# A change to a kernel

A Trainium2 kernel in raw Bass. Each change is traced through the code before it is run; then its result is given, and at the end why.

## The inputs

From the reference program:

~~~python
D_MODEL = 1024
BATCH = 1
SEQ = 2048
DEPTH = 1
HEAD_DIM = 64
MIX_WIDTH = D_MODEL
RWKV_WIDTH = MIX_WIDTH // 2
ATTN_WIDTH = MIX_WIDTH - RWKV_WIDTH
RWKV_HEADS = RWKV_WIDTH // HEAD_DIM
ATTN_Q_HEADS = ATTN_WIDTH // HEAD_DIM
ATTN_KV_HEADS = 2
ATTN_GROUP = ATTN_Q_HEADS // ATTN_KV_HEADS
DECAY_LORA = 64
ICLR_LORA = 64
GATE_LORA = 128
N_DIRS = 2
WINDOW = 128
BLOCK = 128
REL_BUCKETS = 32
REL_MAX_DIST = 128
D_FF = ((8 * D_MODEL // 3 + 127) // 128) * 128
CONV_WIDTH = 3
NORM_EPS = 1e-6
LNX_EPS = 64e-5
RWKV_SPLITS = [RWKV_WIDTH, 2 * RWKV_WIDTH, 3 * RWKV_WIDTH,
               3 * RWKV_WIDTH + DECAY_LORA, 3 * RWKV_WIDTH + DECAY_LORA + ICLR_LORA]
RWKV_COLS = 3 * RWKV_WIDTH + DECAY_LORA + ICLR_LORA + GATE_LORA
KV_COLS = ATTN_KV_HEADS * HEAD_DIM
ATTN_COLS = ATTN_WIDTH + 2 * KV_COLS
N_IN = RWKV_COLS + ATTN_COLS
kernel_name = "hybrid_rwkv7_swa_convglu_encoder"
_drawn_inputs = setup_inputs
def setup_inputs(seed: int = 0) -> dict:
    key = jax.random.key(seed)
    ks = jax.random.split(key, 26)
    L, C = DEPTH, RWKV_WIDTH
    nrm = lambda k, shape, s: jax.random.normal(k, shape, jnp.float32) * s
    return {
        "x": nrm(ks[0], (BATCH, SEQ, D_MODEL), 1.0),
        "g_mix": 1.0 + nrm(ks[1], (L, D_MODEL), 0.02),
        "w_in": nrm(ks[2], (L, D_MODEL, N_IN), D_MODEL ** -0.5),
        "mu_prev": jax.random.uniform(ks[3], (L, RWKV_COLS), jnp.float32, 0.0, 0.5),
        "mu_next": jax.random.uniform(ks[4], (L, RWKV_COLS), jnp.float32, 0.0, 0.5),
        "w0": jax.random.uniform(ks[5], (L, N_DIRS, C), jnp.float32, -6.5, -1.0),
        "w2": nrm(ks[6], (L, N_DIRS, DECAY_LORA, C), 0.1),
        "a0": nrm(ks[7], (L, N_DIRS, C), 0.3),
        "a2": nrm(ks[8], (L, N_DIRS, ICLR_LORA, C), 0.5 * ICLR_LORA ** -0.5),
        "g2": nrm(ks[9], (L, GATE_LORA, C), GATE_LORA ** -0.5),
        "k_k": 0.85 + nrm(ks[10], (L, C), 0.05),
        "k_a": 1.0 + nrm(ks[11], (L, C), 0.05),
        "r_k": nrm(ks[12], (L, RWKV_HEADS, HEAD_DIM), 0.1),
        "lnx_w": 1.0 + nrm(ks[13], (L, C), 0.02),
        "lnx_b": nrm(ks[14], (L, C), 0.01),
        "q_gain": 1.0 + nrm(ks[15], (L, HEAD_DIM), 0.02),
        "k_gain": 1.0 + nrm(ks[16], (L, HEAD_DIM), 0.02),
        "rel_bias": nrm(ks[17], (REL_BUCKETS, ATTN_Q_HEADS), 0.3),
        "sink": nrm(ks[18], (L, ATTN_Q_HEADS), 0.5),
        "w_out": nrm(ks[19], (L, MIX_WIDTH, D_MODEL), MIX_WIDTH ** -0.5),
        "g_ffn": 1.0 + nrm(ks[20], (L, D_MODEL), 0.02),
        "w_up": nrm(ks[21], (L, D_MODEL, 2 * D_FF), D_MODEL ** -0.5),
        "conv_w": nrm(ks[22], (L, CONV_WIDTH, 2 * D_FF), CONV_WIDTH ** -0.5),
        "conv_b": nrm(ks[23], (L, 2 * D_FF), 0.01),
        "w_down": nrm(ks[24], (L, D_FF, D_MODEL), D_FF ** -0.5),
    }
def setup_inputs(seed=0):
    import zlib
    import numpy as np
    out = dict(_drawn_inputs(seed))
    spreads = {}
    factors = {'g_mix': 3.504,
     'w2': 4.276,
     'lnx_w': 28.062,
     'lnx_b': 60.821,
     'q_gain': 8.0,
     'k_gain': 8.0,
     'rel_bias': 7.87,
     'sink': 8.0,
     'g_ffn': 12.647,
     'conv_b': 24.917}
    for name, (base, spread) in spreads.items():
        noise = np.random.default_rng([zlib.crc32(name.encode()), seed]).standard_normal(out[name].shape)
        drawn = base * np.exp(spread * noise) if base else spread * noise
        out[name] = __import__('jax').numpy.asarray(drawn.astype(out[name].dtype))
    for name, factor in factors.items():
        out[name] = (out[name] * factor).astype(out[name].dtype)
    return out
~~~

## The kernel

This version passes the check below. Parts that the changes do not touch are left out, as marked.

~~~python
from contextlib import ExitStack
import numpy as np
import concourse.bass as bass
from concourse import mybir
ALU = mybir.AluOpType
ACT = mybir.ActivationFunctionType
AX_X = mybir.AxisListType.X
F32 = mybir.dt.float32
F32R = mybir.dt.float32r
P = 128
T = 2048
DM = 1024
# ... lines 13 to 15 left out
HD = 64
RW = 512
RU = RW // P
R_TILES = 14
AH = 8
L = 64
NCH = T // L
# ... lines 23 to 58 left out
def semaphores(nc, ctx, phase, names):
    return {n: ctx.enter_context(nc.semaphore(f"{phase}_{n}")) for n in names}
# ... lines 61 to 73 left out
def load_bias(K, sp, loaded, parts):
    rows = K.bias_rows
    for a in parts:
        src = bass.AP(rows.tensor, P - 1 + a * (512 - STEP), [[511, STEP], [BIAS_COPIES * 512, AH], [1, 3 * P]])
        sp.dma_start(K.bias[a * STEP:(a + 1) * STEP], src).then_inc(loaded, 16)
def load_q(K, sp, b, loaded):
    half = AH // 2
    for j in range(2):
        rows = slice(HD * j, HD * j + HD)
        sp.dma_start(K.q[rows, b % 2, half * j:half * j + half],
                     K.q_dram[rows, :, b * P:(b + 1) * P]).then_inc(loaded, 16)
def first_block(nc, K):
# ... lines 86 to 92 left out
    with ExitStack() as ctx:
        sb = lambda n, s, t=F32: ctx.enter_context(nc.sbuf_tensor("first_" + n, s, t))
        ps = lambda n, s: ctx.enter_context(nc.psum_tensor("first_" + n, s, F32))
        S = semaphores(nc, ctx, "first", [
            "const_in", "rb_in", "ones_set", "bias_row", "bias_copied", "bias_out", "gained"]
            + [f"x_in{k}" for k in range(KD)] + ["q_saved0", "q_saved1", "q_in", "bias_in"]
            + ["x_squared", "x_added", "x_summed", "x_rooted", "x_inverted", "scaled", "high", "low",
               "w_in0", "w_in1", "w_hi", "w_lo", "projected", "copied", "squared", "summed", "rooted", "inverted", "normed",
               "turned", "v_copied"])
# ... lines 102 to 124 left out
        def done(eng, name, n):
            if n > 0:
                eng.wait_ge(S[name], n)
# ... lines 128 to 130 left out
        with nc.Block() as block:
            @block.sync
            def _(sp):
# ... lines 134 to 150 left out
                sp.dma_start(K.bias_rows, row.unsqueeze(1).to_broadcast([AH, BIAS_COPIES, 512])).then_inc(
# ... lines 152 to 176 left out
            def _(pe):
# ... lines 178 to 192 left out
                def turn_v(g):
# ... lines 194 to 196 left out
                    for t in range(NT // P):
                        mm = pe.transpose(p_v[:, n % 2, t * P:(t + 1) * P], raw[:, g % 2, t * P:(t + 1) * P],
                                          K.const("ident"))
                    mm.then_inc(S["turned"], 1)
                def body(g, n, m):
# ... lines 202 to 205 left out
                    for k in range(KD):
                        if m == 0:
                            done(pe, "low", n * KD + k + 1)
                        mm = product(pe, p_proj[:, g % 2], w_hi[:, g % 2, k], w_lo[:, g % 2, k],
                                     K.h_hi[:, k, toks(n)], K.h_lo[:, k, toks(n)], k == 0, k == KD - 1)
                    mm.then_inc(S["projected"], 1)
# ... lines 212 to 372 left out
def attention_block(nc, K):
    HH = AH // 2
    HW = HH // 2
# ... lines 376 to 380 left out
    with ExitStack() as ctx:
        sb = lambda n, s: ctx.enter_context(nc.sbuf_tensor("attention_" + n, s, F32))
        ps = lambda n, s: ctx.enter_context(nc.psum_tensor("attention_" + n, s, F32))
        S = semaphores(nc, ctx, "attention", [
            "q_in0", "q_in1", "w_in", "w_hi", "w_lo", "sink_set", "end_sink", "scored", "biased", "exped", "inverted",
            "scaled_pool", "scaled_dve", "turned", "copied_even", "copied_odd", "weighed", "out_copied",
            "out_saved0", "out_saved1"])
# ... lines 388 to 399 left out
        def rows(j):
# ... lines 401 to 405 left out
        def done(eng, name, n):
            if n > 0:
                eng.wait_ge(S[name], n)
# ... lines 409 to 422 left out
        with nc.Block() as block:
            @block.sync
            def _(sp):
# ... lines 426 to 428 left out
                for b in range(NB):
# ... lines 430 to 434 left out
                    for s in range(2):
                        sp.wait_ge(S["out_copied"], 2 * b + s + 1)
                        for odd in range(2):
                            for j in range(2):
                                to = K.attn_out[rows(odd), 2 * j + s, b * P:(b + 1) * P]
                                sp.dma_start(to, o_t[rows(j), b % 2, HW * s + odd]).then_inc(
# ... lines 441 to 444 left out
            def _(pe):
                def score(i, b, h):
# ... lines 447 to 452 left out
                    for i, b, h in items[i:i + 2]:
                        pe.matmul(p_s[:, i % 3, lo:hi], q[rows(i % 2), b % 2, h],
                                  K.k_t[rows(i % 2), b * P - P + lo:b * P - P + hi], start=True,
                                  stop=True).then_inc(S["scored"], 1)
                def turn(i, b, h):
# ... lines 458 to 460 left out
                    for c in range(lo // P, hi // P):
                        mm = pe.transpose(p_t[:, i % 3, c * P:(c + 1) * P],
                                          prob[:, i % PB, c * P:(c + 1) * P], ident)
                    mm.then_inc(S["turned"], 1)
                def weigh(i, b, h):
# ... lines 466 to 472 left out
                    for c in range(lo // P, hi // P):
                        for j in range(2):
                            mm = pe.matmul(p_o[rows(j), g % 2, 0:HW], K.v_tok[:, b - 1 + c, rows(j)],
                                           prob_t[:, g % 2, c, HW * j:HW * j + HW],
                                           start=(c == lo // P), stop=(c == hi // P - 1))
                    mm.then_inc(S["weighed"], 1)
# ... lines 479 to 562 left out
def rwkv_project_block(nc, K):
    RKV = 3 * RU
    with ExitStack() as ctx:
        sb = lambda n, s, t=F32: ctx.enter_context(nc.sbuf_tensor("rwkv_project_" + n, s, t))
        S = semaphores(nc, ctx, "rwkv_project", ["padded", "keep_a", "keep_set", "w_in", "w_hi", "w_lo"]
                       + [f"{n}{b}" for b in range(2)
                          for n in ("projected", "copied", "mixed0", "mixed1", "mixed2", "stored")]
                       + ["lora_copied", "lora_in", "w0_in"])
# ... lines 571 to 573 left out
        sb("ahead", [P, 3 * KD * P])
# ... lines 575 to 578 left out
        p_proj = ctx.enter_context(nc.psum_tensor("p_rwkv", [P, 2, TN, NT], F32))
# ... lines 580 to 582 left out
        with nc.Block() as block:
# ... lines 584 to 617 left out
            def _(pe):
                def tile(g, b, first, last):
                    pe.wait_ge(S["w_lo"], g * 2 + b + 1)
                    for n in range(TN):
# ... lines 622 to 624 left out
                        for k in range(KD):
                            mm = product(pe, p_proj[:, b, n], w_hi[b][:, k], w_lo[b][:, k],
                                         K.h_hi[:, k, toks], K.h_lo[:, k, toks], k == 0, k == KD - 1)
                        mm.then_inc(S[f"projected{b}"], 1)
# ... lines 629 to 696 left out
GATE = {n: slice(RU * j, RU * j + RU) for j, n in enumerate(GATES)}
def gates_block(nc, K):
# ... lines 699 to 706 left out
    with ExitStack() as ctx:
        sb = lambda n, s: ctx.enter_context(nc.sbuf_tensor("gates_" + n, s, F32))
        ps = lambda n, s: ctx.enter_context(nc.psum_tensor("gates_" + n, s, F32))
        S = semaphores(nc, ctx, "gates", [
            "tok_lora", "iclr_lora", "ss", "csum", "sig", "iclr", "sq", "log", "inv", "row", "kk", "b1",
            "ones", "less", "csum_out", "keep", "kd", "kn", "w_in", "k_in0", "k_in1", "saved0", "saved1"])
# ... lines 713 to 730 left out
        def done(eng, name, n):
            if n > 0:
                eng.wait_ge(S[name], n)
# ... lines 734 to 736 left out
        with nc.Block() as block:
# ... lines 738 to 786 left out
            def _(pe):
# ... lines 788 to 793 left out
                def running(g, n, i, d, t):
                    done(pe, "sig", g + 1)
                    done(pe, "csum_out", g - 1)
                    for u in range(RU):
                        mm = pe.matmul(p_csum[:, g % 2, u], sig[:, g % 2, u * P:(u + 1) * P], tri[:, d],
                                       start=True, stop=True)
                    mm.then_inc(S["csum"], 1)
                for g, (n, i, d, j) in enumerate(items):
# ... lines 802 to 818 left out
            def _(act):
# ... lines 820 to 830 left out
                for g, (n, i, d, j) in enumerate(items):
# ... lines 832 to 845 left out
            def _(pool):
                def raw(n):
                    pool.wait_ge(S[f"k_in{n % 2}"], 16 * (n // 2 + 1))
                    done(pool, "kn", n)
                    for u in range(RU):
                        op = nc.gpsimd.tensor_tensor(
                            by_chunk(kk[:, u]), keys[:, n % 2, :, u, :],
                            K.vec("k_k", u).unsqueeze(2).to_broadcast([P, CN, L]), ALU.mult)
# ... lines 854 to 857 left out
                for g, (n, i, d, u) in enumerate(items):
# ... lines 859 to 866 left out
            def _(dve):
# ... lines 868 to 893 left out
                for g, (n, i, d, u) in enumerate(items):
# ... lines 895 to 902 left out
                    nc.vector.tensor_scalar(keep[:, g % 2], iclr[:, g % IRING], K.vec("k_a", u), less[:, u:u + 1],
                                            ALU.mult, ALU.add).then_inc(S["keep"], 1)
                    times_k(g, n, i, d, u)
                    sums_out(g, n, i, d, u)
                    if g in UNIT_AT:
                        unit(UNIT_AT[g])
        end_phase(nc, S)
def recurrence_block(nc, K):
    LAG = 8
    RING = LAG + 1
    GROUP = 4
    NG = NCH // GROUP
    BL = 32
    PARTS = (0.31, 0.62, 0.93, 1.0)
    SLOTS = range(-LAG - 1, NCH)
    live = lambda c: 0 <= c < NCH
    TURNS = 3
    turns = lambda c: range(max(0, (c + LAG) * TURNS), min(NCH // 2, (c + LAG + 1) * TURNS))
    with ExitStack() as ctx:
        def sb(n, *s):
            return [ctx.enter_context(nc.sbuf_tensor(f"rec_{n}{d}", [P, *s], F32)) for d in range(2)]
        def one(n, *s):
            return ctx.enter_context(nc.sbuf_tensor("rec_" + n, [P, *s], F32))
        S = {}
        for n in ("in_even", "in_odd", "v_even", "v_odd", "y_even", "y_odd", "raw_even", "raw_odd", "kept_even",
# ... lines 928 to 934 stand in the diff
        INIT = 6 + 2 * 4
        inp = [K.inp[:, d] for d in range(2)]
        dec = sb("dec", RU, L + 2)
        grow = sb("grow", RU, L)
        ar = sb("ar", RING, RU, 2 * L)
        bt = sb("b", RING, RU, L)
# ... lines 941 to 948 stand in the diff
        xs = sb("xs", RU, L)
        stacked = sb("stacked", 2, RU, 2, L)
        H = sb("H", 2, RU, L)
        ys = sb("ys", 2, RU, L)
        Z = sb("Z", RU, L)
        side = sb("side", RU, L)
        low = sb("low", RU, L)
        E = one("E", 2 * GROUP * RU, BL)
        W = one("W", BL, BL)
        V = one("V", BL, BL)
        part = one("part", BL * BL // 4)
        upper = one("upper", 2 * GROUP * RU, BL)
        lower = one("lower", 2 * GROUP * RU, BL)
        mask_at, mask_cols = columns_at(MASK_COLS)
        masks = one("masks", mask_at["running0"][0])
        mask_of = lambda n: masks[:, mask_at[n][0]:mask_at[n][1]]
        bank = [[ctx.enter_context(nc.psum_tensor(f"rec_bank{j}{d}", [P, RU, P], F32)) for j in range(4)]
                for d in range(2)]
        over_units = lambda m: m.unsqueeze(1).to_broadcast([P, RU, m.shape[-1]])
        at_chunk = lambda c, d: c if d == 0 else NCH - 1 - c
        GROUPS = (("csum", "b1", "kd", "kk"), ("kk", "csum", "b1", "kd"))
        FIRST = (0, 3)
        def given(d, f, name):
            j = 4 if name == "r" else GROUPS[d].index(name)
            return inp[d][:, f % 2, RU * j:RU * j + RU]
        parity = lambda name, c: name + ("_odd" if c % 2 else "_even")
        problems = lambda c, d: slice((c % GROUP * 2 + d) * RU, (c % GROUP * 2 + d) * RU + RU)
        HALVES = [slice(0, 64), slice(64, 128)]
        DIRS = range(2)
        def done(eng, name, d, n):
            if n > 0:
                eng.wait_ge(S[name][d], n)
# ... lines 981 to 985 left out
        def solve(eng, ops, g, i):
# ... lines 987 to 995 left out
            for b in range(BL - 1):
# ... lines 997 to 1002 left out
                ops.tensor_tensor(product, W[:, below, b].unsqueeze(2).to_broadcast([P, n, b + 1]),
                   V[:, b, cols].unsqueeze(1).to_broadcast([P, n, b + 1]), ALU.mult).then_inc(
# ... lines 1005 to 1008 left out
        with nc.Block() as block:
            @block.sync
            def _(sp):
                gat_dram = K.gates.rearrange("c p m t -> p c (m t)")
                rkv_dram = K.rkv.rearrange("c p m t -> p c (m t)")
                def load(f):
                    for d in DIRS:
                        done(sp, "ar", d, f - 1)
# ... lines 1017 to 1030 left out
                def load_v(c):
                    for d in DIRS:
                        done(sp, "y", d, c - 1)
                        sp.dma_start(vtok[d][:, c % 2].rearrange("p m t -> p (m t)"),
                                     K.v_chunks[at_chunk(c, d)]).then_inc(S[parity("v", c)][d], 16)
                        for h in range(2):
                            sp.dma_start(stacked[d][HALVES[1 - h], c % 2, :, h], K.v_chunks[
                                at_chunk(c, d)][HALVES[h]].rearrange("p (m t) -> p m t", t=L)).then_inc(
# ... lines 1039 to 1045 left out
                def first_quarter():
                    chunks = slice(0, NCH // TN)
# ... lines 1048 to 1051 left out
                    for d in DIRS:
                        for name in ("ar", "b", "k", "dec", "grow"):
                            done(sp, name, d, NCH)
# ... lines 1055 to 1063 left out
                for c in SLOTS:
                    if c + LAG + 2 >= 2 and live(c + LAG + 2):
                        load(c + LAG + 2)
                    for r in turns(c):
                        if r + 2 < NCH // 2:
                            load_raw(r + 2)
                    if c == -1:
                        for d in DIRS:
                            for n in ("kept_even", "kept_odd"):
                                sp.wait_ge(S[n][d], 16 * (NCH // 4))
# ... lines 1074 to 1079 left out
                    if c == NCH - 8:
                        first_quarter()
                for d in DIRS:
                    for n in ("y_even", "y_odd"):
                        sp.wait_ge(S[n][d], 16 * (NCH // 2))
                sp.wait_ge(G["first_quarter_in"], 64)
            @block.tensor
            def _(pe):
                ident = K.const("ident")
                def pair(to, lhs, rhs, start=True, stop=True):
                    for rows in HALVES:
                        mm = pe.matmul(to[rows], lhs[rows], rhs[rows], start=start, stop=stop)
                    return mm
                def each(to, lhs, rhs):
                    for u in range(RU):
                        mm = pair(to[:, u], lhs[:, u], rhs[:, u])
                    return mm
                def turned(to, x):
                    for u in range(RU):
                        for rows in HALVES:
                            mm = pe.matmul(to[rows, u], x[rows, u], ident[rows, rows], start=True, stop=True)
                    return mm
                def x_part(c, d):
                    done(pe, "ak_masked", d, c + 1)
                    done(pe, parity("v", c), d, 48 * (c // 2 + 1))
                    done(pe, "h_added", d, c)
                    done(pe, "h_decayed", d, c)
                    to = bank[d][0][:, :, 0:L]
# ... lines 1108 to 1114 stand in the diff
                    done(pe, "x_copied", d, c + 1)
                    each(bank[d][0][:, :, 0:L], Z[d], xs[d]).then_inc(S["u"][d], 1)
                def h_part(c, d):
                    done(pe, "u_copied", d, c + 1)
                    done(pe, "tok_copied", d, c + 1)
                    to = bank[d][0][:, :, 0:L]
                    for u in range(RU):
                        for h, rows in enumerate(HALVES):
                            mm = pe.matmul(to[rows, u], toks[d][:, u, h], stacked[d][:, c % 2, u, h], start=True,
                                           stop=True)
                    mm.then_inc(S["h"][d], 1)
                def y_part(c, d):
                    done(pe, "rb_masked", d, c + 1)
                    done(pe, "merged", d, c + 1)
# ... lines 1129 to 1150 stand in the diff
                    to = bank[d][3].rearrange("p u (j t) -> p u j t", j=2)
                    for u in range(RU):
                        for h, rows in enumerate(HALVES):
                            mm = pe.matmul(to[rows, u, h], bt[d][rows, c % RING, u], ident[rows, rows], start=True,
                                           stop=True)
                    mm.then_inc(S["tok_b"][d], 1)
                def tok_part(c, d):
                    done(pe, "tok_b", d, c + 1)
                    to = bank[d][3].rearrange("p u (j t) -> p u j t", j=2)
                    for u in range(RU):
                        for h, rows in enumerate(HALVES):
                            mm = pe.matmul(to[HALVES[1 - h], u, h], kt[d][rows, c % RING, u], ident[rows, rows],
                                           start=True, stop=True)
                    mm.then_inc(S["tok"][d], 1)
                def v_part(r, d):
                    done(pe, "v_copied", d, r - 1)
                    done(pe, parity("raw", r), d, 16 * (r // 2 + 1))
                    turned(bank[d][3 - r % 2 * 3][:, :, 0:L], raw_v(d, r)).then_inc(S["v"][d], 1)
                def gram(f, d):
                    done(pe, "ar", d, f + 1)
                    done(pe, "b", d, f + 1)
                    done(pe, "rb_masked", d, min(NCH, f - LAG + 2))
                    done(pe, "g_copied", d, f)
                    a, b = ar[d][:, f % RING, :, 0:L], bt[d][:, f % RING]
                    lhs, rhs = (b, a) if d == 0 else (a, b)
                    each(bank[d][2][:, :, 0:L], lhs, rhs).then_inc(S["gram"][d], 1)
                def cross(m, d):
                    done(pe, "spread", d, m + 1)
                    done(pe, "g_copied", d, m + 1)
                    done(pe, "y_copied", d, m)
                    done(pe, "merged", d, m)
                    rhs = side[d] if d == 0 else Z[d]
                    each(bank[d][1][:, :, 0:BL], ring_g[d][:, m % RING], rhs[:, :, 0:BL]).then_inc(
                        S["cross"][d], 1)
                def corner(m, d):
                    done(pe, "m_copied", d, m + 1)
                    if d == 0:
                        lhs, rhs = low[d], Z[d][:, :, BL:L]
                    else:
                        lhs, rhs = side[d], low[d][:, :, 0:BL]
                    each(bank[d][1][:, :, 0:BL], lhs, rhs).then_inc(S["corner"][d], 1)
                pe.wait_ge(G["init"], INIT)
                for c in SLOTS:
                    now, ahead, front = live(c), live(c + 1), live(c + LAG)
                    for go, stage, n in ((now, x_part, c), (ahead, ak_part, c + 1), (now, u_part, c),
                                         (ahead, rb_part, c + 1), (now and c < NCH - 1, h_part, c),
                                         (now, y_part, c), (ahead, tok_b_part, c + 1), (ahead, tok_part, c + 1),
                                         (ahead, cross, c + 1), (front, gram, c + LAG),
                                         (ahead, corner, c + 1)):
                        if go:
                            for d in DIRS:
                                stage(n, d)
                    for r in turns(c):
                        for d in DIRS:
                            v_part(r, d)
            @block.scalar
            def _(act):
                copy = nc.scalar.copy
                half = lambda j: mask_of("halves")[:, j:j + 1]
                act.wait_ge(G["mask_in"], 16)
                act.wait_ge(G["dec_set"], 2)
                def x_copy(c, d):
                    done(act, "x", d, c + 1)
                    copy(xs[d][:, :, :], bank[d][0][:, :, 0:L]).then_inc(S["x_copied"][d], 1)
                def u_copy(c, d):
                    done(act, "u", d, c + 1)
                    done(act, "y", d, c - 1)
                    copy(stacked[d][HALVES[0], c % 2, :, 0], bank[d][0][HALVES[0], :, 0:L])
                    copy(stacked[d][HALVES[1], c % 2, :, 1], bank[d][0][HALVES[1], :, 0:L]).then_inc(
                        S["u_copied"][d], 1)
                def decay(f, d):
                    done(act, parity("in", f), d, 32 * (f // 2 + 1))
                    done(act, "ar", d, f)
                    nc.scalar.activation(dec[d][:, :, 1:L + 1], given(d, f, "csum"), ACT.Exp,
# ... lines 1225 to 1230 left out
                def tok_copy(c, d):
                    done(act, "tok", d, c + 1)
                    done(act, "h", d, c)
                    copy(toks[d][:, :, :, :], bank[d][3].rearrange("p u (j t) -> p u j t", j=2)).then_inc(
# ... lines 1235 to 1245 left out
                def y_copy(c, d):
                    done(act, "y", d, c + 1)
                    done(act, parity("y", c), d, 16 * (c // 2))
                    copy(ys[d][:, c % 2], bank[d][1][:, :, 0:L]).then_inc(S["y_copied"][d], 1)
                def v_copy(r, d):
                    done(act, "v", d, r + 1)
                    done(act, parity("kept", r), d, 16 * (r // 2))
                    copy(vtok[d][:, r % 2], bank[d][3 - r % 2 * 3][:, :, 0:L]).then_inc(S["v_copied"][d], 1)
                    done(act, "v_copied", d, r + 1)
                    act.dma_start(K.v_chunks[at_chunk(r, d)],
                                  vtok[d][:, r % 2].rearrange("p m t -> p (m t)")).then_inc(
                        S[parity("kept", r)][d], 16)
                def cross_copy(m, d):
                    done(act, "cross", d, m + 1)
                    done(act, "corner", d, m)
                    copy(low[d][:, :, 0:BL], bank[d][1][:, :, 0:BL]).then_inc(S["m_copied"][d], 1)
                def gram_copy(f, d):
                    done(act, "diag_b", d, f + 1)
                    done(act, "cross", d, f - RING + 1)
                    copy(ring_g[d][:, f % RING, :, BL:L], bank[d][2][:, :, BL:L]).then_inc(S["g_copied"][d], 1)
                for c in SLOTS:
                    now, ahead, front, after = live(c), live(c + 1), live(c + LAG), live(c + LAG + 1)
                    fresh = (c + 1) % GROUP == 0
                    for go, stage, n in ((now, x_copy, c), (now, u_copy, c), (ahead and not fresh, spread, c + 1),
                                         (after, decay, c + LAG + 1), (now, y_copy, c),
                                         (ahead and fresh, spread, c + 1), (ahead, tok_copy, c + 1),
                                         (after, growth, c + LAG + 1), (ahead, cross_copy, c + 1),
# ... lines 1273 to 1280 left out
            def _(pool):
                tt = nc.gpsimd.tensor_tensor
                def keys(f, d):
                    done(pool, "grow", d, f + 1)
                    done(pool, "y", d, f - RING + 1)
                    tt(bt[d][:, f % RING], given(d, f, "b1"), grow[d][:, :, :], ALU.mult).then_inc(S["b"][d], 1)
                    tt(kt[d][:, f % RING], given(d, f, "kd"), grow[d][:, :, :], ALU.mult).then_inc(S["k"][d], 1)
# ... lines 1288 to 1294 left out
                        for d in DIRS:
                            keys(f, d)
                    if f >= 2 * GROUP and (f - GROUP) // GROUP < NG:
                        solve(pool, nc.gpsimd, (f - GROUP) // GROUP, f % GROUP)
            @block.vector
            def _(dve):
                tt = nc.vector.tensor_tensor
                half = lambda j: mask_of("halves")[:, j:j + 1]
                STEPS = 2 * (BL - 1)
                for d in DIRS:
                    nc.vector.memset(dec[d][:, :, 0:L + 2:L + 1], 1.0).then_inc(G["dec_set"], 1)
                for d in DIRS:
                    for j in (2, 3, 0, 1):
                        nc.vector.memset(bank[d][j][:, :, :], 0.0).then_inc(G["init"], 1)
                dve.wait_ge(G["mask_in"], 16)
                def scaled(f, d):
                    done(dve, "dec", d, f + 1)
                    done(dve, "y", d, f - RING + 1)
                    nc.vector.scalar_tensor_tensor(out=ar[d][:, f % RING, :, 0:L], in0=given(d, f, "kk"),
                                                   scalar=-1.0, in1=dec[d][:, :, 2 * d:2 * d + L],
                                                   op0=ALU.mult, op1=ALU.mult)
                    end = 1 if d else L
                    nc.vector.tensor_copy(dec_end[d][:, f], dec[d][:, :, end])
                    tt(ar[d][:, f % RING, :, L:], given(d, f, "r"), dec[d][:, :, 1:L + 1],
                       ALU.mult).then_inc(S["ar"][d], 1)
# ... lines 1320 to 1331 stand in the diff
                    done(dve, "ar", d, c + 1)
                    done(dve, "y", d, c)
                    done(dve, "h_decayed", d, c)
                    decay = dec_end[d][:, c].unsqueeze(2).to_broadcast([P, RU, L])
                    new, psum = H[d][:, (c + 1) % 2], bank[d][0][:, :, 0:L]
                    if c == 0:
                        tt(new, psum, decay, ALU.mult).then_inc(S["h_decayed"][d], 1)
                        dve.sem_inc(S["h_added"][d], 1)
                        return
                    tt(new, psum, H[d][:, c % 2], ALU.add).then_inc(S["h_added"][d], 1)
                def state_decay(c, d):
                    if c == 0:
                        return
                    done(dve, "h_added", d, c + 1)
                    new = H[d][:, (c + 1) % 2]
                    tt(new, new, dec_end[d][:, c].unsqueeze(2).to_broadcast([P, RU, L]), ALU.mult).then_inc(
                        S["h_decayed"][d], 1)
                def diagonal_a(f, d):
                    done(dve, "gram", d, f + 1)
                    done_all(dve, "turned", f // GROUP)
                    nc.vector.tensor_scalar(E[:, problems(f, d)], bank[d][2][:, :, 0:BL], half(0), None,
                                            ALU.mult).then_inc(S["diag_a"][d], 1)
                def diagonal_b(f, d):
                    done(dve, "diag_a", d, f + 1)
                    at = problems(f, d)
                    nc.vector.scalar_tensor_tensor(out=E[:, at], in0=bank[d][2][:, :, BL:L], scalar=half(1),
# ... lines 1358 to 1371 left out
                def merge(m, d):
                    done(dve, "corner", d, m + 1)
                    right = slice(BL, L) if d == 0 else slice(0, BL)
                    tt(Z[d][:, :, right], bank[d][1][:, :, 0:BL], Z[d][:, :, right], ALU.add).then_inc(
                        S["merged"][d], 1)
                for c in SLOTS:
                    now, ahead, front = live(c), live(c + 1), live(c + LAG)
                    carry = now and c < NCH - 1
                    for go, stage, n in ((front, scaled, c + LAG), (ahead, ak_mask, c + 1),
                                         (ahead, rb_mask, c + 1)):
# ... lines 1382 to 1386 left out
                    if ahead and (c + 1) % GROUP == 0:
# ... lines 1388 to 1395 left out
                    if ahead:
# ... lines 1397 to 1402 left out
def mix_block(nc, K):
# ... lines 1404 to 1407 left out
    with ExitStack() as ctx:
        sb = lambda n, s, t=F32: ctx.enter_context(nc.sbuf_tensor("mix_" + n, s, t))
        ps = lambda n, s: ctx.enter_context(nc.psum_tensor("mix_" + n, s, F32))
        S = semaphores(nc, ctx, "mix", [
            "g2_in", "w_in0", "w_in1", "w_hi", "w_lo", "y_in", "k_in", "v_in", "a_in", "x_in0", "x_in1", "x_in2",
            "saved0", "saved1", "saved2", "both", "key0", "mean", "centred", "squared", "key1",
            "square_mean", "dot", "gate", "log", "inv", "norm0", "bonus", "with_bonus", "gated", "hi", "lo",
            "used", "summed", "added", "x_squared", "gathered", "total", "total_root", "total_inv",
            "x0_in", "x1_in", "h", "h_hi", "h_lo", "up_w_in", "up_w_hi", "up_w_lo", "ahead",
# ... lines 1417 to 1443 left out
        def ahead(s, lag):
# ... lines 1445 to 1453 left out
        def done(eng, name, n):
            if n > 0:
                eng.wait_ge(S[name], n)
# ... lines 1457 to 1461 left out
        with nc.Block() as block:
# ... lines 1463 to 1526 left out
            def _(pe):
                ones = K.const("heads_ones")
                def mean(g, n, u):
                    done(pe, "both", g + 1)
# ... lines 1531 to 1547 left out
                def project(s):
# ... lines 1549 to 1552 left out
                    for i, k in enumerate(ORDER):
                        if m == 0:
                            done(pe, "lo", n * KD + i + 1)
                        mm = product(pe, p_out[:, s % 3], w_hi[:, m, k], w_lo[:, m, k], hi[:, k], lo[:, k],
                                     i == 0, i == KD - 1)
                        if m == KD - 1:
                            mm.then_inc(S["used"], 1)
                        elif i == KD - 1:
                            mm.then_inc(S["summed"], 1)
# ... lines 1562 to 1573 left out
                def up_ahead(i, to):
# ... lines 1575 to 1577 left out
                    for k in range(HALF):
                        mm = part_product(pe, K.up_p[:, to], a_hi[:, k], a_lo[:, k], b_hi[:, k], b_lo[:, k],
                                     k == 0, k == HALF - 1)
                    mm.then_inc(S["ahead"], 1)
# ... lines 1582 to 1586 left out
                pe.wait_ge(S["ahead"], 2)
            @block.scalar
            def _(act):
# ... lines 1590 to 1593 left out
                def high(n):
                    for i, k in enumerate(ORDER):
# ... lines 1596 to 1623 left out
                def part_high(i, name):
                    for c, at in enumerate(chunks):
                        done(act, name, c + 1)
                        nc.scalar.copy(K.b_hi[i][:, at], K.b_sum[i][:, at]).then_inc(S[f"b{i}_hi"], 1)
                for s in slots:
# ... lines 1629 to 1637 left out
                    for i in ahead(s, 2):
# ... lines 1639 to 1653 left out
            def _(pool):
                tt = nc.gpsimd.tensor_tensor
                def sums(g, n, u):
                    done(pool, "y_in", 32 * (n + 1))
                    tt(y[:, 0, :, u], y[:, 0, :, u], y[:, 1, :, u], ALU.add).then_inc(S["both"], 1)
# ... lines 1659 to 1675 left out
            def _(dve):
# ... lines 1677 to 1681 left out
                def low(n):
                    for i, k in enumerate(ORDER):
# ... lines 1684 to 1748 left out
                for s in slots:
# ... lines 1750 to 1763 left out
                    for i in ahead(s, 1):
                        scale(i)
                    for i in ahead(s, 2):
# ... lines 1767 to 1786 left out
def up_block(nc, K):
    G = 2 * FT
    HALF = KD // 2
    with ExitStack() as ctx:
        S = semaphores(nc, ctx, "up", [f"p{i}" for i in UP_PARTS] + [f"a_hi{i}" for i in UP_PARTS]
                       + [f"a_lo{i}" for i in UP_PARTS] + [f"b_hi{i}" for i in UP_PARTS]
                       + [f"b_lo{i}" for i in UP_PARTS]
                       + ["a11_in", "a12_in", "a21_in", "a22_in", "s1_sum", "s2_sum", "s3_sum", "s4_sum",
                          "t1_sum", "t2_sum", "t3_sum", "t4_sum", "s1", "u2", "u4", "c11", "c12", "c21", "c22",
                          "tap0_g", "tap1_g", "tap2_g", "tap0_v", "tap1_v", "tap2_v", "sig", "gated", "out",
# ... lines 1797 to 1801 left out
        bank = lambda i: K.up_p[:, i]
# ... lines 1803 to 1813 left out
        def done(eng, name, n):
            if n > 0:
                eng.wait_ge(S[name], n)
# ... lines 1817 to 1825 left out
        with nc.Block() as block:
# ... lines 1827 to 1871 left out
            def _(pe):
                def part(i, g, to, start):
# ... lines 1874 to 1876 left out
                    for k in range(HALF):
                        if g % FT == 0 and k % 2 == 0:
                            done(pe, f"b_lo{i}", filled(i, n, k // 2))
                        mm = part_product(pe, bank(to), a_hi[:, k], a_lo[:, k], b_hi[:, k], b_lo[:, k],
                                     start and k == 0, k == HALF - 1)
                    mm.then_inc(S[f"p{i}"], 1)
# ... lines 1883 to 1901 left out
            def _(act):
# ... lines 1903 to 1937 left out
                def s1(g):
                    done(act, "p1", g)
                    done(act, "c11", g)
                    copy(s1_sb[:, :], bank(UP_X[g % 2])).then_inc(S["s1"], 1)
                def u2(g):
                    done(act, "p6", g + 1)
                    done(act, "c21", g)
                    copy(u2_sb[:, :], bank(UP_X[g % 2])).then_inc(S["u2"], 1)
                def u4(g):
                    done(act, "p5", g + 1)
                    done(act, "c22", g)
                    copy(u4_sb[:, :], bank(UP_X[g % 2])).then_inc(S["u4"], 1)
                def c12(g):
# ... lines 1951 to 1953 left out
                    copy(raw[:, 0, T1], bank(UP_X[g % 2])).then_inc(S["c12"], 1)
# ... lines 1955 to 2027 left out
            def _(dve):
# ... lines 2029 to 2093 left out
                def c11(g):
# ... lines 2095 to 2097 left out
                    tt(raw[:, 0, T0], bank(UP_Z), s1_sb[:, :], add).then_inc(S["c11"], 1)
                def c22(g):
# ... lines 2100 to 2102 left out
                    tt(raw[:, 1, T1], bank(UP_Y[g % 2]), u4_sb[:, :], add).then_inc(S["c22"], 1)
                def c21(g):
                    done(dve, "p4", g + 1)
                    done(dve, "u2", g + 1)
                    tt(raw[:, 1, T0], bank(UP_Y[g % 2]), u2_sb[:, :], add).then_inc(S["c21"], 1)
# ... lines 2108 to 2136 left out
                for g in range(-1, G + 1):
                    switch = g == LAST
                    now, ahead = live(g), live(g + 1)
                    if live(g - 1):
                        c21(g - 1)
                    if now:
# ... lines 2143 to 2146 left out
                    if ahead:
# ... lines 2148 to 2150 left out
                    if ahead:
# ... lines 2152 to 2155 left out
                    if now:
# ... lines 2157 to 2161 left out
                    if ahead and g >= 0:
                        low(2, g + 1, A["12"])
                    if now:
                        c22(g)
                    if ahead:
# ... lines 2167 to 2187 left out
                    if now:
                        taps(0, g)
                    if ahead:
# ... lines 2191 to 2196 left out
def down_block(nc, K):
    HK = FT // 2
# ... lines 2199 to 2202 left out
    KEEP = 4
    RING = HK - KEEP
    LAG, LAG4 = 2, 5
    with ExitStack() as ctx:
        sb = lambda n, s, t=F32: ctx.enter_context(nc.sbuf_tensor("down_" + n, s, t))
        S = semaphores(nc, ctx, "down", [f"in{i}_{k}" for i in (1, 2, 7, 6) for k in range(HK)]
                       + ["a_hi", "a_lo", "b_hi", "b_lo", "s3_sum", "t3_sum", "s2_sum", "t2_sum", "s1_sum", "t1_sum",
                          "s4_sum", "t4_sum", "summed", "s1", "u2", "u4", "c11", "c12", "c21", "c22",
                          "xa_in", "xb_in", "saved_a", "saved_b"])
# ... lines 2212 to 2222 left out
        ring = lambda k: KEEP + k % RING
# ... lines 2224 to 2231 left out
        def done(eng, name, n):
            if n > 0:
                eng.wait_ge(S[name], n)
        with nc.Block() as block:
# ... lines 2236 to 2346 left out
            def _(dve):
# ... lines 2348 to 2366 left out
                def t1_sum(n, k):
                    if k >= RING:
                        done(dve, "b_lo", step(n, 5, k - RING) + 1)
# ... lines 2370 to 2374 left out
                def after(name, n, m, at_step, to, bank, before=None):
# ... lines 2376 to 2378 left out
                    tt(to[:, m], bank[:, m], to[:, m], add).then_inc(S[name], 1)
# ... lines 2380 to 2400 left out
                def first(n, k, between):
                    if n and between:
                        c21(0, k - 1)
                    if n and 1 <= k <= RING:
# ... lines 2405 to 2418 left out
                def sixth(n, k, between):
# ... lines 2420 to 2423 left out
                    if k >= HK - RING + 1:
                        t1_sum(n, k - (HK - RING + 1))
                def fifth(n, k, between):
# ... lines 2427 to 2430 left out
                    if k + RING - 1 < HK:
                        t1_sum(n, k + RING - 1)
# ... lines 2433 to 2458 left out
def build(nc, d, out):
# ... lines 2460 to 2466 left out
    K.bias_rows = nc.dram_tensor("bias_rows", [AH, BIAS_COPIES, 512], F32, kind=d["_scratch"]).ap()
    K.rkv = nc.dram_tensor("rkv_chunks", [NCH, P, 3 * RU, L], F32, kind=d["_scratch"]).ap()
    K.gates = nc.dram_tensor("gate_chunks", [NCH, P, len(GATES) * RU, L], F32, kind=d["_scratch"]).ap()
    K.q_dram = nc.dram_tensor("q_dram", [P, AH // 2, T], F32, kind=d["_scratch"]).ap()
    K.v_chunks = nc.dram_tensor("v_chunks", [NCH, P, RU * L], F32, kind=d["_scratch"]).ap()
    K.attn_out = nc.dram_tensor("attn_out", [P, RU, T], F32, kind=d["_scratch"]).ap()
    K.y_dirs = nc.dram_tensor("y_dirs", [2, NCH, P, RU * L], F32, kind=d["_scratch"]).ap()
# ... lines 2474 to 2483 left out
def phases(nc, K):
# ... lines 2485 to 2527 left out
    with ExitStack() as up:
# ... lines 2529 to 2538 left out
        K.up_p = up.enter_context(nc.psum_tensor("up_p", [P, 8, NT], F32))
# ... lines 2540 to 2597 left out
~~~

## The check

Each version is built for the chip and then run in the instruction-level simulator with its race detector on. The run must end, and the outputs must be finite and agree with the reference within bounds. A version can fail by a data race, a semaphore race, a deadlock, NaN or inf, wrong values, a read of memory that it has not written, or a refusal by the build. The simulator fills memory that was never written with NaN and refuses most reads of bytes that still belong to an earlier tile.

## Change 1, to the kernel above

~~~diff
--- before.py
+++ after.py
@@ -928,7 +928,7 @@
                   "kept_odd",
                   "dec", "grow", "g_copied", "x_copied", "u_copied", "m_copied", "tok_copied", "v_copied", "y_copied",
                   "spread", "ar", "diag_a", "diag_b", "ak_masked", "rb_masked", "h_added", "h_decayed",
-                  "merged", "b", "k", "gram", "cross", "corner", "x", "u", "h", "ak", "rb", "tok_b", "tok", "y", "v"):
+                  "merged", "b", "k", "gram", "cross", "corner", "x", "u", "h", "ak", "rk", "rb", "tok_b", "tok", "y", "v"):
             S[n] = [ctx.enter_context(nc.semaphore(f"rec_{n}{d}")) for d in range(2)]
         G = {n: ctx.enter_context(nc.semaphore("rec_" + n)) for n in
              ("init", "dec_set", "mask_in", "turned", "solved", "returned", "step", "eye_zero", "eye_set", "first_quarter_in")}
@@ -941,8 +941,8 @@
         kt = sb("k", RING, RU, L)
         dec_end = sb("dec_end", NCH, RU)
         ring_g = sb("g", RING, RU, L)
-        akrk = sb("akrk", 2, RU, 2 * L)
-        rb = sb("rb", 2, RU, L)
+        ak = sb("ak", 2, RU, L)
+        rbrk = sb("rbrk", 2, RU, 2, L)
         toks = sb("toks", RU, 2, L)
         raw_v = lambda d, r: toks[d][:, :, r % 2]
         vtok = sb("vtok", 2, RU, L)
@@ -1108,7 +1108,7 @@
                     for u in range(RU):
                         if c > 0:
                             pair(to[:, u], ar[d][:, c % RING, u, 0:L], H[d][:, c % 2, u], True, False)
-                        mm = pair(to[:, u], akrk[d][:, c % 2, u, 0:L], vtok[d][:, c % 2, u], c == 0, True)
+                        mm = pair(to[:, u], ak[d][:, c % 2, u], vtok[d][:, c % 2, u], c == 0, True)
                     mm.then_inc(S["x"][d], 1)
                 def u_part(c, d):
                     done(pe, "merged", d, c + 1)
@@ -1129,22 +1129,32 @@
                     done(pe, "u_copied", d, c + 1)
                     to = bank[d][1][:, :, 0:L]
                     for u in range(RU):
-                        pair(to[:, u], vtok[d][:, c % 2, u], akrk[d][:, c % 2, u, L:], True, False)
                         if c > 0:
-                            pair(to[:, u], H[d][:, c % 2, u], ar[d][:, c % RING, u, L:], False, False)
+                            pair(to[:, u], H[d][:, c % 2, u], ar[d][:, c % RING, u, L:], True, False)
                         for h, rows in enumerate(HALVES):
-                            mm = pe.matmul(to[rows, u], stacked[d][rows, c % 2, u, h], rb[d][rows, c % 2, u],
-                                           start=False, stop=True)
+                            mm = pe.matmul(to[rows, u], stacked[d][:, c % 2, u, h], rbrk[d][:, c % 2, u, h],
+                                           start=c == 0, stop=True)
                     mm.then_inc(S["y"][d], 1)
                 def ak_part(c, d):
                     done(pe, "ar", d, c + 1)
                     done(pe, "k", d, c + 1)
                     done(pe, "g_copied", d, min(NCH, c + LAG - 1))
-                    each(bank[d][2], kt[d][:, c % RING], ar[d][:, c % RING]).then_inc(S["ak"][d], 1)
+                    to = bank[d][2].rearrange("p u (j t) -> p u j t", j=2)
+                    for u in range(RU):
+                        for h, rows in enumerate(HALVES):
+                            mm = pe.matmul(to[HALVES[1 - h], u, h], kt[d][rows, c % RING, u],
+                                           ar[d][rows, c % RING, u, L:], start=True, stop=True)
+                    mm.then_inc(S["rk"][d], 1)
+                    done(pe, "ak_masked", d, c)
+                    each(bank[d][1][:, :, L:], kt[d][:, c % RING], ar[d][:, c % RING, :, 0:L]).then_inc(S["ak"][d], 1)
                 def rb_part(c, d):
-                    done(pe, "ak_masked", d, c + 1)
-                    each(bank[d][2][:, :, 0:L], bt[d][:, c % RING], ar[d][:, c % RING, :, L:]).then_inc(
-                        S["rb"][d], 1)
+                    done(pe, "rk", d, c + 1)
+                    to = bank[d][2].rearrange("p u (j t) -> p u j t", j=2)
+                    for u in range(RU):
+                        for h, rows in enumerate(HALVES):
+                            mm = pe.matmul(to[rows, u, h], bt[d][rows, c % RING, u], ar[d][rows, c % RING, u, L:],
+                                           start=True, stop=True)
+                    mm.then_inc(S["rb"][d], 1)
                 def tok_b_part(c, d):
                     done(pe, "v_copied", d, NCH // 2)
                     done(pe, "tok_copied", d, c)
@@ -1320,12 +1330,14 @@
                 def ak_mask(c, d):
                     done(dve, "ak", d, c + 1)
                     done(dve, "y", d, c - 1)
-                    tt(akrk[d][:, c % 2], bank[d][2][:, :, :], over_units(mask_of(f"both{d}")), ALU.mult).then_inc(
-                        S["ak_masked"][d], 1)
+                    tt(ak[d][:, c % 2], bank[d][1][:, :, L:], over_units(mask_of(f"both{d}")[:, 0:L]),
+                       ALU.mult).then_inc(S["ak_masked"][d], 1)
                 def rb_mask(c, d):
                     done(dve, "rb", d, c + 1)
                     done(dve, "y", d, c - 1)
-                    tt(rb[d][:, c % 2], bank[d][2][:, :, 0:L], over_units(mask_of(f"both{d}")[:, L:]),
+                    tt(rbrk[d][:, c % 2].rearrange("p u j t -> p (u j) t"),
+                       bank[d][2].rearrange("p u (j t) -> p (u j) t", j=2),
+                       mask_of(f"both{d}")[:, L:].unsqueeze(1).to_broadcast([P, 2 * RU, L]),
                        ALU.mult).then_inc(S["rb_masked"][d], 1)
                 def state(c, d):
                     done(dve, "h", d, c + 1)
~~~

### Trace

1. The hunks, in order.
- Semaphores: a pair "rk" is added.
- SBUF: `akrk` and `rb` are replaced by `ak` [P,2,4,64] and `rbrk` [P,2,4,2,64].
- `x_part`: reads `ak` instead of the first half of `akrk`.
- `y_part`: the separate V product goes away. One 128-row product per head reads `stacked[:, ..., h]` and `rbrk[:, ..., h]`, with `start=c == 0`.
- `ak_part`: rk products go to bank 2, crossed halves, and increment "rk". It then waits on "ak_masked", and the ak products go to `bank[d][1][:, :, L:]`.
- `rb_part`: its wait moves from "ak_masked" to "rk". The output is bank 2, half h at rows h and column group h.
- `ak_mask`: reads bank 1 columns 64 to 127 and writes `ak`.
- `rb_mask`: reads all of bank 2 and writes `rbrk`.

2. Space and names. Per direction the old tensors took 2·4·128·4 = 4096 bytes plus 2·4·64·4 = 2048. The new ones take 2048 plus 4096, so the size is equal. "rk" is created in the same loop as the others and adds two semaphores. Nothing printed still reads `akrk` or `rb` as a tensor.

3. Are the values of y right? Take u=0, h=0. `u_copy` fills `stacked[HALVES[0], ., :, 0]` with U of head 0. `load_v` with h=0 fills `stacked[HALVES[1], ., :, 0]` from V rows 0 to 63. In `rbrk` slot 0, rows 0 to 63 come from rb of `bt` rows 0 to 63, and rows 64 to 127 come from rk of `kt` rows 0 to 63, since the target is `HALVES[1 - h]`. The contraction over 128 rows is UᵀRB + VᵀRK of head 0. For h=1, rows 64 to 127 hold U and rb, and rows 0 to 63 hold V and rk. Both parts take `mask_of(...)[:, L:]`, the mask that each had before. The sum is the old one.

4. Does `rbrk` cover all its bytes? rk writes (rows 64–127, j=0) and (rows 0–63, j=1), while rb writes (rows 0–63, j=0) and (rows 64–127, j=1). Together with u=0..3 that is the whole 2 KiB bank. `rb_mask` waits on "rb", issued after rk, and `rb_part` waits for rk's completion.
The operands of the mask are [P,8,64] three times over, with one PSUM input and fp32 output in SBUF, which VectorE may do.

5. Row tiles in one bank. rk for h=0 uses array rows 0–63 and writes partitions 64–127. rb for h=1 uses rows 64–127 and writes those same partitions. The Trainium skill's PSUM page says TensorE writes from different row tiles into one bank and quadrant collide. `done(pe, "rk", d, c + 1)` separates them. Within rk the two halves write different quadrants. The gram before rk in bank 2 has been evacuated by "g_copied".

6. Accumulation bits. In `y_part` for c>0, `pair` starts both halves of unit u, then each head adds into its own rows. The next unit's start clears bits of a finished group only. For c=0 each head starts alone. The ak products in bank 1 are single start/stop matmuls, and no y group is open when they are issued.

7. Buffer reuse. `ak_mask(c+1)` writes slot (c+1)%2, last read by `x_part(c-1)`. It waits for y count c, so `y_part(c-1)` is complete, and x came before it. `rb_mask` has the same wait for `rbrk`. `stacked` has its V part by the 48·(c//2+1) wait in `x_part`, ahead of y on the PE queue, and its U part by "u_copied".

8. Bank 2 afterwards: `gram(c+LAG)` waits for "rb_masked" at c+2, so the full-bank read of `rb_mask(c+1)` ends before it. The rb increment follows both writers. This bank stays serialised.

9. Bank 1 is now shared by cross, corner, y (columns 0–63) and ak (64–127). Is the reader of ak kept apart from y? In slot 0 PE runs `x_part(0)`, `ak_part(1)`, `u_part(0)`, `rb_part(1)`, `h_part(0)`, `y_part(0)`.
Vector's `ak_mask(1)` waits ak ≥ 2 and y ≥ 0, then reads bank 1.
`y_part(0)` waits rb_masked ≥ 1, merged ≥ 1 and u_copied ≥ 1. rb_masked 1 is `rb_mask(0)`, from slot −1, and merged 1 is `merge(0)`. u_copied 1 is ScalarE's `u_copy(0)`, which depends on u and x. None of them is `ak_mask(1)`.

10. Might an earlier PE wait in the slot supply the order? `x_part(0)` wants ak_masked 1. `ak_part(1)` wants ak_masked 1 and g_copied 8, whose `gram_copy(7)` hangs on slot −1's diagonals. `u_part(0)` wants merged 1 and x_copied 1. `rb_part(1)` wants rk 2, PE's own. `h_part(0)` wants u_copied 1 and tok_copied 1. The only place that wanted ak_masked 2 before y was the old `rb_part`, and that wait was removed. So PE may write bank 1 while Vector reads it, same partitions and same quadrants.

11. Do disjoint columns save it? The PSUM page states that TensorE writing and VectorE reading one bank × quadrant collide even at disjoint columns, and asks for a guard by bank. The passing code is consistent with that: `gram_copy` waits for "diag_b" although both only read bank 2. So the column split does not close this.

12. A middle trip, c=10: `ak_mask(11)` needs ak ≥ 12 and y ≥ 10; `y_part(10)` needs rb_masked 11, merged 11, u_copied 11. The gap is the same. ScalarE's `y_copy(10)` waits y ≥ 11 and reads bank 1 as well, likewise unordered with `ak_mask(11)`. At c=31 `ahead` is false and no pair exists.

13. Another pair: `ak_part(c+1)` writes bank 1, while `merge(c)` reads its columns 0–31 in slot c−1. merged c+1 is awaited only by `u_part(c)`, after ak. The new wait covers `ak_mask(c)`. Whether g_copied at c+LAG implies `merge(c)` depends on Vector's order in lines left out, so that stays undecided.

14. Deadlock: `ak_part(c+1)` waits for `ak_mask(c)`, which depends on ak count c+1 from the previous slot. `rb_part` waits on an increment already issued ahead of it. No cycle appears.

15. Weighing. The arithmetic, sizes, bits and buffer reuse hold. The fault is the PSUM bank 1 conflict between `ak_mask(c+1)` on Vector and `y_part(c)` on PE, first possible at c=0, since no printed wait orders them. A detector that compared only byte ranges would let it through, and that is the remaining room for a pass. The forecast is a race report on bank 1.

Verdict before the run: it fails with a data race (chance of passing: 17 in 100).

### Result

The version failed with a data race.

~~~text
PsumBankConflict: PSUM bank conflict (core 0): PE WRITE(rec_bank10) and the earlier DVE READ(rec_bank10) both use PSUM bank 1, partitions 0-31, and nothing orders them: the earlier instruction is DVE instruction #839 and engine PE is only synchronized with DVE instructions through #836.
Prior Instruction I-20402 : DVE TensorTensor wait:S[rec_corner0]>=1 out=[dt.float32@rec_Z0_set+32:[[256, 128], [64, 4], [1, 32]]] in=[dt.float32@rec_bank10_set:[[512, 128], [128, 4], [1, 32]], dt.float32@rec_Z0_set+32:[[256, 128], [64, 4], [1, 32]]] op=AluOpType.add  update:S[rec_merged0]++1
Current Instruction I-8430 :  PE Matmult wait:S[rec_ak_masked0]>=1 out=[dt.float32@rec_bank10_set+64:[[512, 64], [1, 64]]] in=[dt.float32@rec_ar0_set+512:[[4608, 64], [1, 64]], dt.float32@rec_k0_set+256:[[2304, 64], [1, 64]]] start_tensor_calc=True stop_tensor_calc=True tile_size=(64, 64) tile_position=(0, 0) 
~~~

## Trying a fix

The reported pair is the one step 13 left undecided. `rec_bank10` is `bank[0][1]`. DVE #839 is `merge(0)`, reading columns 0-31; the PE write at +64 with `rec_k0_set+256` is `ak_part(1)`. PE is synchronized only through #836, and its new wait, `ak_masked` >= 1, covers `ak_mask(0)`, not the later merge. Moving ak into `bank[d][1][:, :, L:]` set this off. `ak_part(c)` must wait for merged >= c. The same move leaves steps 9-12 open: `y_part(c)` must wait for `ak_mask(c+1)`, capped at NCH, which also puts `y_copy(c)` after that read. In slot -1 no `y_part` stands between `ak_part(0)` and `cross(0)`, so `cross(m)` takes ak_masked >= m+1 as well. Waits on the PE side keep the new layout and guard the whole bank.

~~~diff
--- before.py
+++ after.py
@@ -1125,4 +1125,5 @@
                     mm.then_inc(S["h"][d], 1)
                 def y_part(c, d):
+                    done(pe, "ak_masked", d, min(NCH, c + 2))
                     done(pe, "rb_masked", d, c + 1)
                     done(pe, "merged", d, c + 1)
@@ -1140,4 +1141,5 @@
                     done(pe, "k", d, c + 1)
                     done(pe, "g_copied", d, min(NCH, c + LAG - 1))
+                    done(pe, "merged", d, c)
                     to = bank[d][2].rearrange("p u (j t) -> p u j t", j=2)
                     for u in range(RU):
@@ -1186,4 +1188,5 @@
                     each(bank[d][2][:, :, 0:L], lhs, rhs).then_inc(S["gram"][d], 1)
                 def cross(m, d):
+                    done(pe, "ak_masked", d, m + 1)
                     done(pe, "spread", d, m + 1)
                     done(pe, "g_copied", d, m + 1)
~~~

Every reader of bank 1 is then awaited before the next PE write there. `merge(c-1)` hangs on `corner(c-1)`, already issued, and `ak_mask(c+1)` on ak >= c+2 and y >= c, both earlier on PE, so no cycle appears; the cap holds at chunk 31. The new risk is a hidden second fault, such as the mixed 64-row and 128-row tiles of `y_part` in one bank, or an order in left-out lines. That leaves a pass likely. Chance of passing: 80 in 100.

The patched version passed the check.

The run confirms a pass of the patched version, not run on a chip, so the fault is cured; no wait was tested alone. The wait in `cross` may be redundant: PE issued `cross(0, 0)` before the reported write, and no conflict was reported there. At the top of `ak_part`, `done(pe, "merged", d, c)` also holds back the rk products for bank 2, giving up their overlap with `merge`, which bank 1 does not require.

## Why change 1 failed

The deciding rule, no two engines unordered on one bank × quadrant even at disjoint columns, stands in the Trainium skill's PSUM page and in the message. Before the change ak lay in bank 2, with its own waits there, while cross, corner, merge and y shared bank 1 under "merged" and "y_copied". On a chip the overlap is possible and would then raise `PSUM_COLLISION` with wrong reads, so the harm is real; not run there.

The trace in hindsight. The forecast was right, but the pair it named first is not the reported one. Steps 9 to 11 found the right kind of fault in bank 1, `ak_mask(c+1)` against `y_part(c)`. On the failing version's printed lines that pair is also unordered, though no run reported it; the patched version orders it.

Step 13 left the reported pair "undecided" over left-out lines; the message settles it as unordered. That step is false in "merged c+1 is awaited only by `u_part(c)`": `y_part(c)` and `cross(c+1)` wait for it too, though both come after `ak_part(c+1)`. Step 15's "The fault is" names only the `y_part` pair.

To carry over. When a product moves to another PSUM bank, list every read and write of that bank by other engines in the same quadrants, disjoint columns included. Find what orders each before or after the new write, directly or through other waits. Do the same for the product's new reader against the other engines' accesses to that bank. A wait that the producer's queue meets only after the new write does not order an earlier access before it.
